# A change to a kernel

A Trainium2 kernel in raw Bass. Each change is traced through the code before it is run; then its result is given, and at the end why.

## The inputs

From the reference program:

~~~python
D_MODEL = 1024
BATCH = 1
SEQ = 512
DEPTH = 4
N_MIXERS = 3
HEAD_DIM = 64
N_HEADS = D_MODEL // HEAD_DIM
Q_BLOCK = 128
NSA_KV_GROUPS = 4
NSA_CMP_LEN = 32
NSA_CMP_STRIDE = 16
NSA_CMP_HIDDEN = 256
NSA_SEL_LEN = 64
NSA_TOP_N = 16
NSA_WINDOW = 512
NSA_IN_DIM = N_HEADS * HEAD_DIM + 6 * NSA_KV_GROUPS * HEAD_DIM + 3 * N_HEADS
SB_IN_DIM = 3 * N_HEADS * HEAD_DIM
SWA_KV_HEADS = 2
SWA_WINDOW = 128
SWA_IN_DIM = (N_HEADS + 2 * SWA_KV_HEADS) * HEAD_DIM
D_FF = 2816
CONV_WIDTH = 3
RMS_EPS = 1e-6
NEG_INF = -1e30
SEL_FORCE = 1e4
N_NSA_LAYERS = (DEPTH + 2) // 3
N_SB_LAYERS = (DEPTH + 1) // 3
N_SWA_LAYERS = DEPTH // 3
kernel_name = "hybrid_nsa_stickbreak_swasink_convffn"
_drawn_inputs = setup_inputs
def setup_inputs(seed: int = 0) -> dict:
    key = jax.random.key(seed)
    ks = jax.random.split(key, 20)
    f32 = jnp.float32
    hd = N_HEADS * HEAD_DIM
    def nrm(k, shape, fan_in):
        return jax.random.normal(k, shape, f32) * fan_in ** -0.5
    return {
        'x': jax.random.normal(ks[0], (BATCH, SEQ, D_MODEL), f32),
        'norm_g': 1.0 + 0.1 * jax.random.normal(ks[1], (DEPTH, 4, D_MODEL), f32),
        'nsa_w_in': nrm(ks[2], (N_NSA_LAYERS, D_MODEL, NSA_IN_DIM), D_MODEL),
        'nsa_cmp_pos': 0.1 * jax.random.normal(ks[3], (N_NSA_LAYERS, 2, NSA_CMP_LEN, HEAD_DIM), f32),
        'nsa_cmp_w1': nrm(ks[4], (N_NSA_LAYERS, 2, NSA_CMP_LEN * HEAD_DIM, NSA_CMP_HIDDEN), NSA_CMP_LEN * HEAD_DIM),
        'nsa_cmp_w2': nrm(ks[5], (N_NSA_LAYERS, 2, NSA_CMP_HIDDEN, HEAD_DIM), NSA_CMP_HIDDEN),
        'nsa_w_out': nrm(ks[6], (N_NSA_LAYERS, hd, D_MODEL), hd),
        'sb_w_in': nrm(ks[7], (N_SB_LAYERS, D_MODEL, SB_IN_DIM), D_MODEL),
        'sb_w_out': nrm(ks[8], (N_SB_LAYERS, hd, D_MODEL), hd),
        'swa_w_in': nrm(ks[9], (N_SWA_LAYERS, D_MODEL, SWA_IN_DIM), D_MODEL),
        'swa_sinks': 0.5 * jax.random.normal(ks[10], (N_SWA_LAYERS, N_HEADS), f32),
        'swa_w_out': nrm(ks[11], (N_SWA_LAYERS, hd, D_MODEL), hd),
        'ffn_w_up': nrm(ks[12], (DEPTH, D_MODEL, 2 * D_FF), D_MODEL),
        'ffn_conv_w': nrm(ks[13], (DEPTH, CONV_WIDTH, 2 * D_FF), CONV_WIDTH),
        'ffn_conv_b': 0.02 * jax.random.normal(ks[14], (DEPTH, 2 * D_FF), f32),
        'ffn_w_down': nrm(ks[15], (DEPTH, D_FF, D_MODEL), D_FF),
    }
def setup_inputs(seed=0):
    import zlib
    import numpy as np
    out = dict(_drawn_inputs(seed))
    spreads = {}
    factors = {}
    for name, (base, spread) in spreads.items():
        noise = np.random.default_rng([zlib.crc32(name.encode()), seed]).standard_normal(out[name].shape)
        drawn = base * np.exp(spread * noise) if base else spread * noise
        out[name] = jnp.asarray(drawn.astype(out[name].dtype))
    for name, factor in factors.items():
        out[name] = (out[name] * factor).astype(out[name].dtype)
    return out
~~~

## The kernel

This version passes the check below. Parts that the changes do not touch are left out, as marked.

~~~python
from contextlib import ExitStack
import numpy as np
import concourse.bass as bass
from concourse import mybir
F32 = mybir.dt.float32
F32R = mybir.dt.float32r
ALU = mybir.AluOpType
ACT = mybir.ActivationFunctionType
AX_X = mybir.AxisListType.X
P = 128
D = 1024
# ... lines 12 to 17 stand in the diff
G = 4
R = H // G
SG = 2
DFF = 2816
FC = DFF // P
CMP_LEN, CMP_STRIDE, CMP_HID = 32, 16, 256
# ... lines 24 to 29 left out
RING = 4
AHEAD = 3
UP_PANELS = FC // 2
UP_UNITS = 4 * UP_PANELS
DOWN_UNITS = FC
OUT_UNITS = 2 * DC // 2
# ... lines 36 to 42 left out
class Marks:
    def __init__(self, sem, start=0):
        self.sem, self.n, self.off, self.first = sem, start, None, start
    def then(self, ins):
        ins.then_inc(self.sem, 1)
        self.n += 1
        return self.n if self.off is None else self.off + self.n
# ... lines 50 to 59 left out
        self.kinds = kinds
        self.mix_u, self.out_u, self.up_u, self.down_u = [], [], [], []
        self.mix_p, self.out_p, self.up_p, self.down_p = [], [], [], []
# ... lines 63 to 79 left out
def hybrid_layers(nc, ins, out, kinds=KIND):
    plan = Plan(kinds)
    base0 = (nc.sbuf_base + 63) // 64 * 64
    with ExitStack() as ctx:
        def sem(name):
            return ctx.enter_context(nc.semaphore(name))
        K = 1024
        A_ = 96 * K
        T_ = 184 * K
        class Space:
            def __init__(self, start, end):
                self.at, self.end = start, end
            def __call__(self, name, shape, dt):
                size = int(np.prod(shape[1:])) * (2 if dt == mybir.dt.bfloat16 else 4)
                t = nc.alloc_sbuf_tensor_at(name, shape, dt, offset=base0 + self.at)
                self.at += (size + 31) // 32 * 32
                assert self.at <= self.end, (name, self.at, self.end)
                return t
        fixed = Space(0, A_)
        h = fixed("h", [P, DC, T], F32)
        xh = fixed("xh", [P, DC, T], F32R)
        xl = fixed("xl", [P, DC, T], F32R)
        w_raw = fixed("w_raw", [P, RING, 1024], F32)
        w_hi = fixed("w_hi", [P, RING, 1024], F32R)
        w_lo = fixed("w_lo", [P, RING, 1024], F32R)
        small = Space(T_, 208 * K - 128)
        ones = small("ones", [P, P], F32)
        norm_g = small("norm_g", [P, DEPTH * 4, DC], F32)
# ... lines 108 to 113 stand in the diff
        ffn_t = Space(t_start, t_start + 16 * K + 256)
        ident = Space(t_start + 16 * K + 256, small.end)("ident", [P, P], F32)
        xo = ffn_t("xo", [P, 4, T + 2], F32)
        cv = ffn_t("cv", [P, 4, T], F32)
        norm_t = Space(t_start, small.end)
        sq = norm_t("sq", [P, 4, T], F32)
        ss = norm_t("ss", [P, T], F32)
        rn = norm_t("rn", [P, T], F32)
        dh = norm_t("dh", [P, 2, T], F32)
# ... lines 123 to 130 stand in the diff
        x_landed = [sem(f"x_landed{k}") for k in range(DC // 2)]
        raw_landed = [sem(f"raw_landed{k}") for k in range(RING)]
        hi_done = sem("hi_done")
        split_done = sem("split_done")
        bank_done = sem("bank_done")
        units_done = sem("units_done")
        evac_v = sem("evac_v")
        evac_s = sem("evac_s")
        ones_set = sem("ones_set")
        v_chain = sem("v_chain")
        s_chain = sem("s_chain")
        g_chain = sem("g_chain")
        sq_done = sem("sq_done")
# ... lines 144 to 151 stand in the diff
        sqh_done = sem("sqh_done")
        ssh_done = sem("ssh_done")
        rsum_done = sem("rsum_done")
        rsum_read = sem("rsum_read")
        rb_done = sem("rb_done")
        zeros_set = sem("zeros_set")
# ... lines 158 to 166 left out
        for kind in kinds:
# ... lines 168 to 170 left out
        def panel_free(pe, p, i=None, step=0):
            if p >= 2:
                pe.wait_ge(evac_v, at(i, step, v_after[p - 1]))
                if s_after[p - 1]:
                    pe.wait_ge(evac_s, s_after[p - 1])
        def bank(p, o):
            return psum[:, 4 * (p % 2) + o, :]
        def load_unit(sp, src, u, i=None):
            if u >= RING or i is not None:
                sp.wait_ge(split_done, at(i, 4, u - RING + 1))
            sp.dma_start(w_raw[:, u % RING, :], src).then_inc(raw_landed[u % RING], 16)
# ... lines 182 to 192 left out
        def split_hi(act, u, i=None):
            if u >= plan.units:
                return
            act.wait_ge(raw_landed[u % RING], at(i, 16, 16 * (u // RING + 1)))
            if u >= RING or i is not None:
                act.wait_ge(units_done, at(i, 4, u - RING + 1))
            nc.scalar.activation(w_hi[:, u % RING, :], w_raw[:, u % RING, :], ACT.Copy).then_inc(hi_done, 1)
        def split_lo(dve, u, i=None):
            if u >= plan.units:
                return
            dve.wait_ge(hi_done, at(i, 4, u + 1))
            nc.vector.tensor_tensor(w_lo[:, u % RING, :], w_raw[:, u % RING, :],
                                    w_hi[:, u % RING, :].bitcast(F32), ALU.subtract).then_inc(split_done, 1)
# ... lines 206 to 223 left out
        def unit_products(pe, p, u, xhi, xlo, first, last, i=None, between=None):
            pe.wait_ge(split_done, at(i, 4, u + 1))
            unit_matmuls(p, u, xhi, xlo, first, last, last, between)
        def unit_matmuls(p, u, xhi, xlo, first, last, by_bank, between=None):
            wh = w_hi[:, u % RING, :].rearrange("p (k o c) -> p k o c", k=2, c=P)
            wl = w_lo[:, u % RING, :].rearrange("p (k o c) -> p k o c", k=2, c=P)
            order = [(k, o) for o in range(4) for k in range(2)] if by_bank else [(k, o) for k in range(2) for o in range(4)]
            for k, o in order:
                if between and k == 0:
                    between(o)
                nc.tensor.matmul(bank(p, o), wh[:, k, o, :], xhi(k), start=(first and k == 0), stop=False)
                nc.tensor.matmul(bank(p, o), wl[:, k, o, :], xhi(k), start=False, stop=False)
                mm = nc.tensor.matmul(bank(p, o), wh[:, k, o, :], xlo(k), start=False, stop=(last and k == 1))
                if by_bank and k == 1 and o < 3:
                    mm.then_inc(bank_done, 1)
            mm.then_inc(units_done, 1)
        def first_panel(pe, p, u0, n):
            panel_free(pe, p)
            for j in range(4):
                u = u0 + j
                wh = w_hi[:, u % RING, :].rearrange("p (k o c) -> p k o c", k=2, c=P)
# ... lines 245 to 258 stand in the diff
            def sums_taken(o):
                if o == (2 if by_token else 3):
                    pe.wait_ge(rsum_read, n + 1)
            for j in range(4):
                pe.wait_ge(split_done, u0 + j + 1)
                unit_matmuls(p, u0 + j, lambda k: xh[:, 2 * j + k, :], lambda k: xl[:, 2 * j + k, :], j == 0, j == 3,
                             False) if j else first_by_bank(p, u0, sums_taken)
        def first_by_bank(p, u, before):
            wh = w_hi[:, u % RING, :].rearrange("p (k o c) -> p k o c", k=2, c=P)
            wl = w_lo[:, u % RING, :].rearrange("p (k o c) -> p k o c", k=2, c=P)
            for o in range(4):
                before(o)
                for k in range(2):
                    nc.tensor.matmul(bank(p, o), wh[:, k, o, :], xh[:, k, :], start=(k == 0), stop=False)
                    nc.tensor.matmul(bank(p, o), wl[:, k, o, :], xh[:, k, :], start=False, stop=False)
                    mm = nc.tensor.matmul(bank(p, o), wh[:, k, o, :], xl[:, k, :], start=False, stop=False)
            mm.then_inc(units_done, 1)
        def x_panel(pe, p, u0, n, i=None, step=0, turn=4, ready=None, output=False, before=None, between=None):
            panel_free(pe, p, i, step)
            for j in range(4):
# ... lines 279 to 282 left out
                pe.wait_ge(split_done, at(i, turn, pe_u + 1))
                unit_matmuls(p, pe_u, lambda k: xh[:, 2 * j + k, :], lambda k: xl[:, 2 * j + k, :], j == 0, j == 3,
                             output and j == 3, between if j == 3 else None)
        def pe_rsum(pe, n, p, by_token):
            pe.wait_ge(ssh_done, 8 * (n + 1))
            panel_free(pe, p)
            mm = nc.tensor.matmul(bank(p, 3), ones[:], ss[:], start=True, stop=True)
            if by_token:
                for t in range(TC):
                    mm = nc.tensor.matmul(bank(p, 2)[:, t:t + 1], ss[:, t * P:(t + 1) * P], ones[:, 0:1],
                                          start=(t == 0), stop=(t == TC - 1), skip_group_check=True)
            mm.then_inc(rsum_done, 1)
# ... lines 295 to 303 stand in the diff
        def pe_post(pe, s, p, o):
# ... lines 305 to 330 stand in the diff
            m = ch.then(nc.gpsimd.tensor_tensor(ss[:], sq[:, 0, :], sq[:, 1, :], ALU.add))
            pool.wait_ge(sq_done, 8 * s + 3)
            pool.wait_ge(g_chain, m)
            m = ch.then(nc.gpsimd.tensor_tensor(ss[:], ss[:], sq[:, 2, :], ALU.add))
            pool.wait_ge(sq_done, 8 * s + 4)
# ... lines 336 to 345 stand in the diff
                                               xh[:, c, :].bitcast(F32), ALU.mult, ALU.subtract).then_inc(x_ready, 1)
            if u is None:
                for c in range(DC):
                    dve.wait_ge(x_landed[c // 2], 16)
                    low(c)
# ... lines 351 to 384 stand in the diff
            for c in range(2, DC):
                pool.wait_ge(sqh_done, 8 * (s + 1) + c + 1)
                pool.wait_ge(ssh_done, 8 * (s + 1) + c)
                nc.gpsimd.tensor_tensor(ss[:], ss[:], sq[:, c % 4, :], ALU.add).then_inc(ssh_done, 1)
        def pe_ffn(pe, l, n):
            u0, p0 = plan.up_u[l], plan.up_p[l]
# ... lines 391 to 397 left out
            for half in range(2):
                d0, p = plan.down_u[l] + FC // 2 * half, plan.down_p[l] + half
                s = 2 * l + 1 if kinds[0] else l
                panel_free(pe, p)
                turns = (FC // 2 - 2) // 4
                def down_unit(k, i=None):
                    pe.wait_ge(a_ready, at(i, 8, FC * l + 2 * k + 2))
# ... lines 405 to 415 left out
        def act_ffn_panel(act, l, p, i, steps):
# ... lines 417 to 419 left out
            if 0 in steps:
                if i is None or p == 0:
                    act.wait_ge(conv_landed, 32 * (l + 1))
                for q in (0, 1, 2, 3):
# ... lines 424 to 426 left out
                    nc.scalar.activation(cv[:, o, :], xo[:, o, 2:T + 2], ACT.Identity, bias=conv_b[:, bass.ds(cc, 1)],
                                         scale=conv_w[:, 2, bass.ds(cc, 1)]).then_inc(tap_done, 1)
# ... lines 429 to 432 left out
            if 2 in steps:
                for a in range(2):
                    act.wait_ge(prod_done, n2 + (a + 1))
                    nc.scalar.activation(ah[:, bass.ds(col + a, 1), :], cv[:, 2 + a, :], ACT.Copy).then_inc(ah_done, 1)
        def dve_ffn_panel(dve, ch, l, p, i, steps):
# ... lines 438 to 441 left out
            if 0 in steps:
                dve.wait_ge(units_done, at(i, 8, plan.up_u[l] + 4 * (p + 1)))
                if l or p:
                    dve.wait_ge(conv_done, n4)
                for q in range(4):
# ... lines 447 to 449 left out
                    nc.vector.tensor_tensor(xo[:, o, 2:T + 2], bank(pp, o), rb[:], ALU.mult).then_inc(xo_done, 1)
                dve.wait_ge(xo_done, n4 + 4)
                dve.sem_inc(evac_v, 1)
            for a in range(2):
                if 1 + a in steps:
# ... lines 455 to 460 left out
                    for o, m in zip((a, 2 + a), marks):
                        cc = col + (a + FC * (o // 2))
                        dve.wait_ge(v_chain, m)
                        nc.vector.scalar_tensor_tensor(
                            cv[:, o, :], xo[:, o, 0:T], conv_w[:, 0, bass.ds(cc, 1)], cv[:, o, :], ALU.mult, ALU.add).then_inc(conv_done, 1)
# ... lines 466 to 470 left out
        def pool_ffn(pool, l):
            with pool.Fori(0, UP_PANELS) as i:
                for a in range(2):
                    pool.wait_ge(silu_done, i * 2 + (2 * UP_PANELS * l + a + 1))
                    pool.wait_ge(conv_done, i * 4 + (4 * UP_PANELS * l + 2 * a + 2))
                    nc.gpsimd.tensor_tensor(cv[:, 2 + a, :], cv[:, a, :], cv[:, 2 + a, :], ALU.mult).then_inc(prod_done, 1)
        def act_ffn(act, ch, l, n, s):
# ... lines 478 to 490 left out
            d0 = plan.down_u[l]
# ... lines 492 to 496 left out
        def split_hi8(act, u, i):
            act.wait_ge(raw_landed[u % RING], i * 32 + 16 * (u // RING + 1))
            act.wait_ge(units_done, i * 8 + (u - RING + 1))
            nc.scalar.activation(w_hi[:, u % RING, :], w_raw[:, u % RING, :], ACT.Copy).then_inc(hi_done, 1)
        def split_lo8(dve, u, i):
            dve.wait_ge(hi_done, i * 8 + (u + 1))
            nc.vector.tensor_tensor(w_lo[:, u % RING, :], w_raw[:, u % RING, :],
                                    w_hi[:, u % RING, :].bitcast(F32), ALU.subtract).then_inc(split_done, 1)
        def dve_ffn(dve, ch, l, n, s):
            u0 = plan.up_u[l]
# ... lines 507 to 512 left out
            with dve.Fori(0, (UP_PANELS - 1) // 2) as i:
                ch.enter(i, 8)
                for k in range(2):
                    for j in range(4):
                        c = u0 + 4 * (k + 1) + j + AHEAD
                        split_lo8(dve, c, i)
                        dve_ffn_panel(dve, ch, l, k, i, (j,))
            ch.leave((UP_PANELS - 1) // 2)
# ... lines 521 to 530 stand in the diff
        slopes = tail(2048, "slopes", [P, H])
        sinks = tail(2112, "sinks", [P, H])
        mins = tail(2176, "mins", [P, 32])
        rsums = tail(2304, "rsums", [P, 32])
        coef = tail(2432, "coef", [P, 2, TC])
        esink = tail(2720, "esink", [P, 2, TC])
        neg_sinks = tail(2752, "neg_sinks", [P, H])
        soft = Space(t_start, t_start + 16 * K + 256)
# ... lines 539 to 542 left out
        stats = Space(tb_at, soft.end)("stats", [P, 4, TC, H], F32)
        ns = Space(A_, T_)
# ... lines 545 to 662 left out
        def sp_mixer(sp, l, kind):
# ... lines 664 to 667 left out
            if l:
                sp.wait_ge(units_done, plan.mix_u[l])
            if kind == "nsa":
                for dst, src in ((gw, "nsa_gw"), (w2k, "nsa_w2k"), (w2v, "nsa_w2v"), (pos, "nsa_pos")):
                    sp.dma_start(dst[:], ins[src][j]).then_inc(mix_landed, 16)
                for dst, src in ((dcm, "dcm"), (seen, "seen"), (dist, "dist"), (slopes, "slopes"), (sinks, "sinks")):
                    sp.dma_start(dst[:], ins[src]).then_inc(mix_landed, 16)
# ... lines 675 to 685 left out
        def kv_panel(pe, p, us, js=range(4)):
            if 0 in js:
                panel_free(pe, p)
            for j in js:
                u = us[j]
                pe.wait_ge(split_done, u + 1)
                wh = w_hi[:, u % RING, :].rearrange("p (k c) -> p k c", k=2)
                wl = w_lo[:, u % RING, :].rearrange("p (k c) -> p k c", k=2)
                for k in range(2):
# ... lines 695 to 698 left out
                    for t in range(TC):
                        tok = slice(t * P, (t + 1) * P)
                        mm = three(bank(p, 2 + t // 2)[:, 256 * (t % 2):256 * (t % 2) + 256], xh[:, c, tok], xl[:, c, tok],
                                   wh[:, k, 256:512], wl[:, k, 256:512], c == 0 and t % 2 == 0, c == DC - 1,
                                   skip_group_check=True)
                mm.then_inc(units_done, 1)
        def act_k(act, l, b, c0, n_o, rep=1):
            for o in range(n_o):
                act.wait_ge(kt_done, kc_before[l] + c0 + o + 1)
                for a in range(2):
                    g = 2 * o + a
                    src = ktmp[64 * a:64 * a + 64, o, :].unsqueeze(1).to_broadcast([64, rep, T])
                    for e in (a, 1 - a):
                        nc.scalar.activation(kh[b][64 * e:64 * e + 64, g * rep:(g + 1) * rep, :], src, ACT.Copy).then_inc(kh_done, 1)
        def dve_k_low(dve, ch, l, b, c0, n_o, rep=1):
# ... lines 714 to 757 left out
        def heads_loop(engine, ahead, turn, late=None):
# ... lines 759 to 764 left out
        def pe_attention(pe, l, kind):
# ... lines 766 to 784 left out
            def turn(it, more):
# ... lines 786 to 793 left out
                def values(s):
# ... lines 795 to 799 left out
                    for j in range(nk):
                        mm = nc.tensor.matmul(psum[:, 6 + job % 2, i * DH:(i + 1) * DH], pt[:, s % 2, j * P:(j + 1) * P],
                                              vt[b][:, k0 + j, bass.ds(it * DH, DH)], start=(j == 0), stop=(j == nk - 1),
                                              skip_group_check=True)
# ... lines 804 to 816 left out
        def dve_attention(dve, ch, l, kind, late=None):
# ... lines 818 to 826 left out
            def biased(it, s):
# ... lines 828 to 835 left out
                bias = tb[:, r % 2, T - nk * P:T] if kind == "nsa" else tb[:, r % 2, 2 * P - nk * P:2 * P]
                c = 4 * job + i
                dve.sem_inc(v_passed, 1)
                x = nc.vector.tensor_tensor_reduce(out=sp_[:, s % 4, 0:nk * P], in0=psum[:, s % 4, 0:nk * P], in1=bias,
                                                   scale=1.0, scalar=3e38, op0=ALU.add, op1=ALU.min,
# ... lines 841 to 850 left out
            def turn(it, more):
                def output(job, steps):
# ... lines 853 to 868 left out
                    if 3 in steps:
# ... lines 870 to 873 left out
                        if kind == "nsa":
                            dve.wait_ge(oa_done, it * (n // 4) + (OM_FREE + oa0 + job - 1))
                            nc.vector.tensor_tensor(om[:, job % 2, :, :], bk, bc, ALU.mult).then_inc(om_done, 1)
                        else:
                            nc.vector.tensor_tensor(ot[:, :, bass.ds((it * R + r) * DH, DH)], bk, bc, ALU.mult).then_inc(om_done, 1)
# ... lines 879 to 911 left out
        def act_attention(act, l, kind, late=None):
# ... lines 913 to 916 left out
            def queries(it, r):
# ... lines 918 to 921 left out
                nc.scalar.activation(qs[s_, r % 2, :], qt[s_, bass.ds(it * 2 + r // 2, 1), :], ACT.Copy).then_inc(qh_done, 1)
            def turn(it, more):
                def exps(s):
# ... lines 925 to 931 left out
                    nc.scalar.activation(sp_[:, s % 4, 0:nk * P], sp_[:, s % 4, 0:nk * P], ACT.Exp, scale=-1.0,
                                         bias=mins[:, c:c + 1], accum_out=rsums[:, c:c + 1]).then_inc(exp_done, 1)
                    if kind == "swa" and i == 0:
                        act.wait_ge(om_done, it * (n // 4) + (OM_FREE + j0 + job - 1))
                        nc.scalar.activation(esink[:, job % 2, :], mins[:, 4 * job:4 * job + 4], ACT.Exp, scale=1.0,
                                             bias=esink_bias(it, r)).then_inc(es_done, 1)
                def copy(s):
# ... lines 939 to 941 left out
                    nc.scalar.activation(pt[:, 1, 0:nk * P], psum[:, 5, 0:nk * P], ACT.Copy).then_inc(pts_done, 1)
# ... lines 943 to 957 left out
        def pool_attention(pool, l, kind):
# ... lines 959 to 962 left out
            def table(it, r):
                if r >= 2:
                    pool.wait_ge(sm_done, it * n + (s0 + 4 * nb * (r - 1)))
                pool.sem_inc(g_passed, 1)
                nc.gpsimd.tensor_tensor(tb[:, r % 2, 0:w], dist[:, 0:w],
                                        slopes[:, bass.ds(it * R + r, 1)].to_broadcast([P, w]), ALU.mult).then_inc(tb_done, 1)
            def turn(it, more):
                def add(job):
# ... lines 971 to 975 left out
                    pool.sem_inc(g_passed, 1)
                    nc.gpsimd.tensor_tensor(dst, dst, om[:, job % 2, :, :], ALU.add).then_inc(oa_done, 1)
# ... lines 978 to 995 left out
        def act_turn_o(act, l, p):
            for c in range(DC):
                act.wait_ge(ott_done, 8 * l + c + 1)
                nc.scalar.activation(xh[:, c, :], bank(p + 1, c % 4), ACT.Copy).then_inc(oh_done, 1)
        def dve_turn_o(dve, l, p):
            for c in range(DC):
                dve.wait_ge(oh_done, 8 * l + c + 1)
                nc.vector.tensor_tensor(xl[:, c, :], bank(p + 1, c % 4), xh[:, c, :].bitcast(F32), ALU.subtract).then_inc(o_ready, 1)
        def pe_out(pe, l, src):
            p, u = plan.out_p[l], plan.out_u[l]
            def turn_next(j):
                if j in (1, 2):
                    pe_turn_o(pe, l, src, p, (2 * j + 2, 2 * j + 3))
            pe_turn_o(pe, l, src, p, range(4))
# ... lines 1010 to 1012 left out
        def act_out(act, l):
            u = plan.out_u[l]
            split_his(act, u, 6)
            act_squares(act, 2 * l, 0, plan.out_p[l], u + 4)
            split_his(act, u + 6, 2)
            act_squares(act, 2 * l, 1, plan.out_p[l] + 1, u + 8)
            split_hi(act, u + 8 + AHEAD)
# ... lines 1020 to 1029 stand in the diff
            first_panel(pe, p0, u0, n)
            pe_rsum(pe, n, p0 + 1, True)
            after_rsum(pe, p0 + 1, u0 + 4, n, True)
            panel_free(pe, A)
            pe.wait_ge(gw_ready, k + 1)
            for c in range(DC):
                mm = three(bank(A, 3)[0:48, :], gwh[:, c, :], gwl[:, c, :], xh[:, c, :], xl[:, c, :], c == 0, c == DC - 1)
            mm.then_inc(gate_sum, 1)
            def hidden(j):
# ... lines 1039 to 1041 left out
                pe.wait_ge(split_done, u + 1)
                for q in range(4):
                    m, cols = 4 * (j % 4) + q, slice(CMP_HID * q, CMP_HID * (q + 1))
# ... lines 1045 to 1048 left out
            def queries(j):
# ... lines 1050 to 1052 left out
                pe.wait_ge(split_done, u + 1)
# ... lines 1054 to 1058 left out
            def cmp_scores(half):
                for i in (2 * half, 2 * half + 1):
                    for hp in range(H // 2):
                        mm = nc.tensor.matmul(bank(C, i)[:, 2 * NB * hp:2 * NB * (hp + 1)], qt[:, hp, i * P:(i + 1) * P],
                                              ck[:, 2 * hp // R, :, :].rearrange("p a n -> p (a n)"), start=True, stop=True,
                                              skip_group_check=True)
# ... lines 1065 to 1139 left out
        def act_nsa(act, ch, l):
# ... lines 1141 to 1144 left out
            nc.scalar.activation(gwh[:], gw[:], ACT.Copy).then_inc(gw_hi, 1)
            split_his(act, u0 + 4, 2)
            for c in range(2):
                act.wait_ge(xcf_done, 2 * k + c + 1)
                nc.scalar.activation(xch[c][:], xcf[c][:], ACT.Copy).then_inc(xch_done, 1)
# ... lines 1150 to 1153 left out
            act.wait_ge(s_chain, m)
            act.sem_inc(gates_done, 1)
# ... lines 1156 to 1159 left out
            act.wait_ge(s_chain, m)
            act.sem_inc(evac_s, 1)
            act.sem_inc(hb_done, 1)
            nc.scalar.preload_act_table_set(LN_EXP)
            split_his(act, u0 + 19, 5)
            def exps(half):
                act.wait_ge(ca_done, 2 * k + half + 1)
                v = sp_[:, 2 * half:2 * half + 2, :]
                nc.scalar.activation(v, v, ACT.Exp, scale=-1.0).then_inc(ce_done, 1)
            def mixed(i):
# ... lines 1170 to 1172 left out
                act.wait_ge(s_chain, m)
                act.sem_inc(co_ready, 1)
# ... lines 1175 to 1188 left out
        def dve_nsa(dve, ch, l):
# ... lines 1190 to 1207 left out
            for c in range(2):
                for g in range(G):
                    for half in range(2):
                        src = strided(u2, c, g, 8 * half)
# ... lines 1212 to 1343 left out
        def act_swa(act, ch, l):
# ... lines 1345 to 1349 left out
            for t in range(TC):
                for g in range(SG):
                    src = bank(p0 + 1, 1)[:, t * P + g * DH:t * P + (g + 1) * DH]
# ... lines 1353 to 1459 left out
        def act_sb(act, ch, l):
# ... lines 1461 to 1464 left out
            def values(half):
                act.wait_ge(units_done, u0 + 20 + 4 * half)
                for t in range(TC):
                    m = ch.then(nc.scalar.activation(sv_t[:, t, 512 * half:512 * half + 512], bank(p0 + 4 + half, t), ACT.Copy,
                                                     scale=rt[:, t:t + 1]))
                act.wait_ge(s_chain, m)
                act.sem_inc(evac_s, 1)
                act.sem_inc(v_ready, 1)
# ... lines 1473 to 1476 left out
            def sigmoids(s):
# ... lines 1478 to 1480 left out
                nc.scalar.activation(keep[:, s % 4, :], psum[:, s % 4, :], ACT.Sigmoid, scale=-1.0).then_inc(keep_done, 1)
# ... lines 1482 to 1484 left out
            def copy(s):
# ... lines 1486 to 1488 left out
                nc.scalar.activation(wt[:, s % 4, :], psum[:, 4 + s % 2, :], ACT.Copy).then_inc(wt_done, 1)
            def output(c):
                act.wait_ge(spv_done, n0 + 10 * (c // 2) + 9 + c % 2)
                pair = so_t[:, :, 4 * (c // 2) * DH:4 * (c // 2 + 1) * DH].rearrange("p t (e q d) -> p e q t d", e=2, q=2)
                nc.scalar.activation(pair[:, :, c % 2, :, :], psum[:, 6 + c % 2, :].rearrange("p (e t d) -> p e t d", e=2, d=DH),
                                     ACT.Copy).then_inc(so_done, 1)
# ... lines 1495 to 1512 left out
        def dve_sb(dve, ch, l):
# ... lines 1514 to 1527 left out
            def sticks(s):
                buf, parts = left[2 * (0, 1, 0, 1, 2)[s // 2 % 5] + s % 2], sb_tile(s)
                dve.wait_ge(keep_done, n0 + s + 1)
                for q, (e, i, at_) in enumerate(parts):
                    n = (i + 1) * P
                    lo = at_ + q
# ... lines 1534 to 1536 left out
                dve.wait_ge(v_chain, m)
# ... lines 1538 to 1561 left out
        def _(sp):
            sp.dma_start(norm_g[:], ins["norm_g"]).then_inc(consts_landed, 16)
            sp.dma_start(ident[:], ins["ident"]).then_inc(consts_landed, 16)
            for k in range(DC // 2):
                sp.dma_start(h[:, 2 * k:2 * k + 2, :], ins["x"][:, 2 * k:2 * k + 2, :]).then_inc(x_landed[k], 16)
# ... lines 1567 to 1577 left out
            last = per * len(kinds) - 1
            for c in range(DC):
                sp.wait_ge(h_done, 8 * last + c + 1)
                sp.dma_start(out[:, c, :], h[:, c, :]).then_inc(out_landed, 16)
            sp.wait_ge(out_landed, 16 * DC)
        @block.tensor
        def _(pe):
            pe.sem_inc(pv_done, 1)
            pe.wait_ge(ones_set, 1)
# ... lines 1587 to 1591 left out
        def _(act):
            ch = Marks(s_chain)
            nc.scalar.preload_act_table_set(LN_EXP)
            act.wait_ge(ones_set, 1)
            act.wait_ge(consts_landed, 32)
            act_update(act, -1, 0, True)
            for l, kind in enumerate(kinds):
                last = l == len(kinds) - 1
                if kind:
                    act_mixer(act, ch, l, kind)
                    act_rn(act, ch, 2 * l, plan.out_p[l] + 1)
                    act_update(act, 2 * l, 4 * l + 2)
                s = per * l + per - 1
                act_ffn(act, ch, l, s, s)
                act_rn(act, ch, s, plan.down_p[l] + 1)
                if not last:
                    act_update(act, s, 4 * l + 4)
        @block.vector
        def _(dve):
# ... lines 1611 to 1626 stand in the diff
            pool.sem_inc(oa_done, OM_FREE)
            pool_h_squares(pool, -1)
            for l, kind in enumerate(kinds):
                last = l == len(kinds) - 1
                if kind:
                    pool_mixer(pool, ch, l, kind)
# ... lines 1633 to 1637 left out
                if not last:
# ... lines 1639 to 1642 left out
def layout(x, norm_g, nsa_w_in, nsa_cmp_pos, nsa_cmp_w1, nsa_cmp_w2, nsa_w_out, sb_w_in, sb_w_out,
# ... lines 1644 to 1692 left out
def kernel(**inputs):
# ... lines 1694 to 1699 left out
    ins = {k: nc.dram_tensor(k, v.shape, mybir.dt.from_np(v.dtype), kind="ExternalInput").ap() for k, v in arrays.items()}
# ... lines 1701 to 1705 left out
~~~

## The check

Each version is built for the chip and then run in the instruction-level simulator with its race detector on. The run must end, and the outputs must be finite and agree with the reference within bounds. A version can fail by a data race, a semaphore race, a deadlock, NaN or inf, wrong values, a read of memory that it has not written, or a refusal by the build. The simulator fills memory that was never written with NaN and refuses most reads of bytes that still belong to an earlier tile.

## Change 1, to the kernel above

~~~diff
--- before.py
+++ after.py
@@ -12,6 +12,7 @@
 T = 512
 DC = D // P
 TC = T // P
+TH = T // 2
 DEPTH = 4
 H = 16
 DH = 64
@@ -108,6 +109,7 @@
         conv_w = small("conv_w", [P, 3, 2 * FC], F32)
         conv_b = small("conv_b", [P, 2 * FC], F32)
         eps = small("eps", [P, 1], F32)
+        gg = small("gg", [P, 2 * DEPTH - 1], F32)
         rt = small("rt", [P, TC], F32)
         rb = small("rb", [P, T], F32)
         t_start = small.at
@@ -123,8 +125,8 @@
         arena = Space(A_, T_)
         ah = arena("ah", [P, FC, T], F32R)
         al = arena("al", [P, FC, T], F32R)
-        mix_u = Space(A_, T_)("mix_u", [P, DC, T], F32)
-        ffn_u = Space(16 * K, 32 * K)("ffn_u", [P, DC, T], F32)
+        mix_u = Space(A_, T_)("mix_u", [P, 4, T], F32)
+        ffn_u = Space(24 * K, 32 * K)("ffn_u", [P, 4, T], F32)
         psum = ctx.enter_context(nc.psum_tensor("psum", [P, 8, 512], F32))
         consts_landed = sem("consts_landed")
         conv_landed = sem("conv_landed")
@@ -144,8 +146,11 @@
         ss_done = sem("ss_done")
         ssum_done = sem("ssum_done")
         r_done = sem("r_done")
+        sqa_done = sem("sqa_done")
+        hg_done = sem("hg_done")
+        xa_done = sem("xa_done")
+        gg_done = sem("gg_done")
         u_done = sem("u_done")
-        dh_done = sem("dh_done")
         h_done = sem("h_done")
         xh_done = sem("xh_done")
         x_ready = sem("x_ready")
@@ -245,14 +250,24 @@
                 wl = w_lo[:, u % RING, :].rearrange("p (k o c) -> p k o c", k=2, c=P)
                 for k in range(2):
                     c = 2 * j + k
-                    pe.wait_ge(xh_done, 8 * n + c + 1)
-                    pe.wait_ge(split_done, u + 1)
-                    for o in range(4):
-                        nc.tensor.matmul(bank(p, o), wh[:, k, o, :], xh[:, c, :], start=(c == 0), stop=False)
-                        nc.tensor.matmul(bank(p, o), wl[:, k, o, :], xh[:, c, :], start=False, stop=False)
+                    parts = [(0, T)] if c or n == 0 else [(0, TH), (TH, T)]
+                    for lo, hi in parts:
+                        if hi < T:
+                            pe.wait_ge(xa_done, n)
+                        else:
+                            pe.wait_ge(xh_done, 8 * n + c + 1)
+                        pe.wait_ge(split_done, u + 1)
+                        for o in range(4):
+                            if o == 3 and hi < T:
+                                pe.wait_ge(r_done, 2 * n)
+                            nc.tensor.matmul(bank(p, o)[:, lo:hi], wh[:, k, o, :], xh[:, c, lo:hi], start=(c == 0 and lo == 0), stop=False,
+                                             skip_group_check=True)
+                            nc.tensor.matmul(bank(p, o)[:, lo:hi], wl[:, k, o, :], xh[:, c, lo:hi], start=False, stop=False,
+                                             skip_group_check=True)
                     pe.wait_ge(x_ready, 8 * n + c + 1)
                     for o in range(4):
-                        mm = nc.tensor.matmul(bank(p, o), wh[:, k, o, :], xl[:, c, :], start=False, stop=(c == DC - 1))
+                        mm = nc.tensor.matmul(bank(p, o), wh[:, k, o, :], xl[:, c, :], start=False, stop=(c == DC - 1),
+                                              skip_group_check=True)
                 mm.then_inc(units_done, 1)
         def after_rsum(pe, p, u0, n, by_token):
             panel_free(pe, p)
@@ -295,9 +310,9 @@
         def act_rb(act, ch, n, p, by_token):
             act.wait_ge(rsum_done, n + 1)
             if by_token:
-                act.wait_ge(s_chain, ch.then(nc.scalar.activation(rt[:], bank(p, 2)[:, 0:TC], ACT.Ln, bias=eps[:], scale=1.0 / D)))
+                act.wait_ge(s_chain, ch.then(nc.scalar.activation(rt[:], bank(p, 2)[:, 0:TC], ACT.Ln, bias=eps[:])))
                 nc.scalar.activation(rt[:], rt[:], ACT.Exp, scale=-0.5)
-            a = nc.scalar.activation(rb[:], bank(p, 3), ACT.Ln, bias=eps[:], scale=1.0 / D)
+            a = nc.scalar.activation(rb[:], bank(p, 3), ACT.Ln, bias=eps[:])
             a.then_inc(rsum_read, 1)
             act.wait_ge(rsum_read, n + 1)
             nc.scalar.activation(rb[:], rb[:], ACT.Exp, scale=-0.5).then_inc(rb_done, 1)
@@ -305,26 +320,39 @@
             if o == 2:
                 panel_free(pe, p + 1)
                 pe.wait_ge(ss_done, s + 1)
-                nc.tensor.matmul(bank(p + 1, 3), ones[:], ss[:], start=True, stop=False)
+                for a in range(2):
+                    nc.tensor.matmul(mean_half(p, a), ones[:], ss[:, TH * a:TH * a + TH], start=True, stop=False)
             for c in ((), (), (0,), (1,), (2, 3))[o]:
-                pe.wait_ge(sq_done, 8 * s + 5 + c)
-                mm = nc.tensor.matmul(bank(p + 1, 3), ones[:], sq[:, c, :], start=False, stop=(c == 3))
-            if o == 4:
-                mm.then_inc(ssum_done, 1)
+                for a in range(2):
+                    if c == 3 and a == 0:
+                        pe.wait_ge(sqa_done, s + 1)
+                    else:
+                        pe.wait_ge(sq_done, 8 * s + 5 + c)
+                    mm = nc.tensor.matmul(mean_half(p, a), ones[:], sq[:, c, TH * a:TH * a + TH], start=False, stop=(c == 3))
+                    if c == 3:
+                        mm.then_inc(ssum_done, 1)
+        def mean_half(p, a):
+            return bank(p + 1, 2 + a)[:, 0:TH]
         def act_squares(act, s, half, p, u_end):
             if half:
                 act.wait_ge(ss_done, s + 1)
+                if s < 2 * len(kinds) - 1:
+                    nc.scalar.activation(dh[:, 1, :], h[:, 0, :], ACT.Copy, scale=norm_g[:, 2 * s + 2, 0:1]).then_inc(hg_done, 1)
             for o in range(4):
                 if o < 3:
                     act.wait_ge(bank_done, 6 * s + 3 * half + o + 1)
                 else:
                     act.wait_ge(units_done, u_end)
-                nc.scalar.activation(sq[:, o, :], bank(p, o), ACT.Square).then_inc(sq_done, 1)
-        def dve_take_u(dve, s, p, half, u):
+                if half and o == 3:
+                    nc.scalar.activation(sq[:, 3, 0:TH], bank(p, 3)[:, 0:TH], ACT.Square).then_inc(sqa_done, 1)
+                    nc.scalar.activation(sq[:, 3, TH:T], bank(p, 3)[:, TH:T], ACT.Square).then_inc(sq_done, 1)
+                else:
+                    nc.scalar.activation(sq[:, o, :], bank(p, o), ACT.Square).then_inc(sq_done, 1)
+        def dve_take_u(dve, s, p, u):
             for o in range(4):
-                dve.wait_ge(sq_done, 8 * s + 4 * half + o + 1)
-                nc.vector.tensor_copy(u[:, 4 * half + o, :], bank(p, o)).then_inc(u_done, 1)
-            dve.wait_ge(u_done, 8 * s + 4 * half + 4)
+                dve.wait_ge(sq_done, 8 * s + o + 1)
+                nc.vector.tensor_copy(u[:, o, :], bank(p, o)).then_inc(u_done, 1)
+            dve.wait_ge(u_done, 4 * s + 4)
             dve.sem_inc(evac_v, 1)
         def pool_sum_squares(pool, ch, s):
             pool.wait_ge(sq_done, 8 * s + 2)
@@ -336,10 +364,12 @@
             pool.wait_ge(g_chain, m)
             nc.gpsimd.tensor_tensor(ss[:], ss[:], sq[:, 3, :], ALU.add).then_inc(ss_done, 1)
         def act_rn(act, ch, s, p):
-            act.wait_ge(ssum_done, s + 1)
-            act.wait_ge(s_chain, ch.then(nc.scalar.activation(rn[:], bank(p + 1, 3), ACT.Ln, bias=eps[:], scale=1.0 / D)))
-            nc.scalar.activation(rn[:], rn[:], ACT.Exp, scale=-0.5).then_inc(r_done, 1)
-        def dve_update(dve, s, u, g_post, g_pre):
+            for a in range(2):
+                half = slice(TH * a, TH * a + TH)
+                act.wait_ge(ssum_done, 2 * s + a + 1)
+                act.wait_ge(s_chain, ch.then(nc.scalar.activation(rn[:, half], mean_half(p, a), ACT.Ln, bias=eps[:])))
+                nc.scalar.activation(rn[:, half], rn[:, half], ACT.Exp, scale=-0.5).then_inc(r_done, 1)
+        def dve_update(dve, ch, s, u, p, u_split, g_post, g_pre):
             def low(c):
                 dve.wait_ge(xh_done, 8 * (s + 1) + c + 1)
                 nc.vector.scalar_tensor_tensor(xl[:, c, :], h[:, c, :], norm_g[:, g_pre, c:c + 1],
@@ -351,34 +381,71 @@
                     if c % 2:
                         split_lo(dve, c // 2)
                 return
-            dve.wait_ge(r_done, s + 1)
-            for c in range(DC):
-                if c >= 2:
-                    dve.wait_ge(h_done, 8 * s + c - 1)
-                nc.vector.scalar_tensor_tensor(dh[:, c % 2, :], u[:, c, :], norm_g[:, g_post, c:c + 1],
-                                               rn[:], ALU.mult, ALU.mult).then_inc(dh_done, 1)
-                if c and g_pre is not None:
-                    dve.wait_ge(h_done, 8 * s + c)
-                    low(c - 1)
-                dve.wait_ge(dh_done, 8 * s + c + 1)
-                nc.vector.tensor_tensor(h[:, c, :], h[:, c, :], dh[:, c % 2, :], ALU.add).then_inc(h_done, 1)
-            if g_pre is not None:
+            def update(c):
+                if c < 4:
+                    src, d = u[:, c, :], dh[:, c % 2, :]
+                else:
+                    src = d = bank(p, c - 4)
+                dve.wait_ge(v_chain, ch.then(nc.vector.scalar_tensor_tensor(d, src, norm_g[:, g_post, c:c + 1], rn[:], ALU.mult, ALU.mult)))
+                nc.vector.tensor_tensor(h[:, c, :], h[:, c, :], d, ALU.add).then_inc(h_done, 1)
+            for a in range(2):
+                half = slice(TH * a, TH * a + TH)
+                dve.wait_ge(r_done, 2 * s + a + 1)
+                if g_pre is not None:
+                    dve.wait_ge(v_chain, ch.then(nc.vector.scalar_tensor_tensor(dh[:, 0, half], u[:, 0, half], gg[:, s:s + 1], rn[:, half],
+                                                                                ALU.mult, ALU.mult)))
+                    dve.wait_ge(hg_done, s + 1)
+                    x = nc.vector.tensor_tensor(xh[:, 0, half], dh[:, 0, half], dh[:, 1, half], ALU.add)
+                    if a == 0:
+                        x.then_inc(xa_done, 1)
+                    else:
+                        x.then_inc(xh_done, 1)
+            if g_pre is None:
+                for c in range(DC):
+                    if c >= 2:
+                        dve.wait_ge(h_done, 8 * s + c - 1)
+                    update(c)
                 dve.wait_ge(h_done, 8 * s + DC)
-                low(DC - 1)
+                dve.sem_inc(evac_v, 1)
+                return
+            dve.wait_ge(xh_done, 8 * (s + 1) + 1)
+            update(1)
+            update(0)
+            dve.wait_ge(h_done, 8 * s + 2)
+            low(0)
+            low(1)
+            for c in range(2, DC):
+                update(c)
+                if c == 4:
+                    split_lo(dve, u_split)
+                dve.wait_ge(h_done, 8 * s + c + 1)
+                low(c)
+            dve.sem_inc(evac_v, 1)
         def act_update(act, s, g_pre, first_units=False):
-            for c in range(DC):
-                if s < 0:
-                    act.wait_ge(x_landed[c // 2], 16)
-                else:
-                    act.wait_ge(h_done, 8 * s + c + 1)
+            def high(c):
                 nc.scalar.activation(xh[:, c, :], h[:, c, :], ACT.Copy, scale=norm_g[:, g_pre, c:c + 1]).then_inc(xh_done, 1)
+            def square(c):
                 if c >= 4:
                     act.wait_ge(ssh_done, 8 * (s + 1) + c - 3)
-                elif s >= 0:
-                    act.wait_ge(ssum_done, s + 1)
                 nc.scalar.activation(sq[:, c % 4, :], h[:, c, :], ACT.Square).then_inc(sqh_done, 1)
-                if first_units and c % 2:
-                    split_hi(act, c // 2)
+            if s < 0:
+                for c in range(DC):
+                    act.wait_ge(x_landed[c // 2], 16)
+                    high(c)
+                    square(c)
+                    if first_units and c % 2:
+                        split_hi(act, c // 2)
+                return
+            act.wait_ge(xh_done, 8 * (s + 1) + 1)
+            act.wait_ge(h_done, 8 * s + 1)
+            high(1)
+            act.wait_ge(h_done, 8 * s + 2)
+            square(0)
+            square(1)
+            for c in range(2, DC):
+                act.wait_ge(h_done, 8 * s + c + 1)
+                high(c)
+                square(c)
         def pool_h_squares(pool, s):
             pool.wait_ge(sqh_done, 8 * (s + 1) + 4)
             nc.gpsimd.tensor_tensor(ss[:], sq[:, 0, :], sq[:, 1, :], ALU.add).then_inc(ssh_done, 2)
@@ -521,10 +588,8 @@
             dve_ffn_panel(dve, ch, l, UP_PANELS - 1, None, (0, 1, 2, 3))
             d0 = plan.down_u[l]
             split_los(dve, d0, FC // 2 + 2)
-            dve_take_u(dve, s, plan.down_p[l], 0, ffn_u)
+            dve_take_u(dve, s, plan.down_p[l], ffn_u)
             split_los(dve, d0 + FC // 2 + 2, FC // 2 - 2)
-            dve_take_u(dve, s, plan.down_p[l] + 1, 1, ffn_u)
-            split_lo(dve, d0 + FC + AHEAD)
         def tail(off, name, shape, dt=F32):
             return Space(t_start + 16 * K + 256 + 512 + off, small.end)(name, shape, dt)
         dist = tail(0, "dist", [P, T])
@@ -1020,10 +1085,8 @@
         def dve_out(dve, l):
             u = plan.out_u[l]
             split_los(dve, u, 6)
-            dve_take_u(dve, 2 * l, plan.out_p[l], 0, mix_u)
+            dve_take_u(dve, 2 * l, plan.out_p[l], mix_u)
             split_los(dve, u + 6, 2)
-            dve_take_u(dve, 2 * l, plan.out_p[l] + 1, 1, mix_u)
-            split_lo(dve, u + 8 + AHEAD)
         def pe_nsa(pe, l):
             k, n, u0, p0 = nsa_before[l], 2 * l, plan.mix_u[l], plan.mix_p[l]
             A, B, S, C, W = p0 + 2, p0 + 3, p0 + 4, p0 + 5, p0 + 6
@@ -1611,16 +1674,20 @@
             ch = Marks(v_chain)
             dve.sem_inc(om_done, OM_FREE)
             nc.vector.memset(eps[:], EPS)
-            nc.vector.memset(ones[:], 1.0).then_inc(ones_set, 1)
-            dve_update(dve, -1, None, None, 0)
+            nc.vector.memset(ones[:], 1.0 / D).then_inc(ones_set, 1)
+            dve.wait_ge(consts_landed, 32)
+            nc.vector.tensor_tensor(gg[:], norm_g[:, 1:15:2, 0:1].rearrange("p s o -> p (s o)"),
+                                    norm_g[:, 2:16:2, 0:1].rearrange("p s o -> p (s o)"), ALU.mult).then_inc(gg_done, 1)
+            dve.wait_ge(gg_done, 1)
+            dve_update(dve, ch, -1, None, None, None, None, 0)
             for l, kind in enumerate(kinds):
                 last = l == len(kinds) - 1
                 if kind:
                     dve_mixer(dve, ch, l, kind)
-                    dve_update(dve, 2 * l, mix_u, 4 * l + 1, 4 * l + 2)
+                    dve_update(dve, ch, 2 * l, mix_u, plan.out_p[l] + 1, plan.up_u[l] + AHEAD, 4 * l + 1, 4 * l + 2)
                 s = per * l + per - 1
                 dve_ffn(dve, ch, l, s, s)
-                dve_update(dve, s, ffn_u, 4 * l + 3, None if last else 4 * l + 4)
+                dve_update(dve, ch, s, ffn_u, plan.down_p[l] + 1, plan.down_u[l] + FC + AHEAD, 4 * l + 3, None if last else 4 * l + 4)
         @block.gpsimd
         def _(pool):
             ch = Marks(g_chain)
~~~

### Trace

1. Hunks in order.
   - `TH`=256.
   - `gg` [P,7] is added to `small`.
   - `mix_u` and `ffn_u` shrink to 4 chunks, and `ffn_u` moves to 24K..32K.
   - Semaphores `sqa_done`, `hg_done`, `xa_done`, `gg_done` come in; `dh_done` goes.
   - `first_panel` splits chunk 0 into token halves.
   - `act_rb` drops `scale=1.0 / D`.
   - `pe_post` puts the mean in banks 2 and 3 of panel p+1.
   - `act_squares` writes h0·g into `dh[:, 1]` and halves the last square.
   - `dve_take_u` copies only half 0.
   - `act_rn` works by halves.
   - `dve_update` writes xh chunk 0 and updates chunks 4..7 in PSUM.
   - `act_update` is reordered.
   - The half-1 takes and their `split_lo` leave `dve_ffn` and `dve_out`.
   - `ones` becomes 1/D, `gg` is computed, and the calls pass new arguments.

2. Space in `small`, which has 24·1024−128 = 24448 bytes. ones 512, norm_g 512, conv_w 528→544, conv_b 176→192, eps 32, gg 28→32, rt 32, rb 2048: t_start is at 3904. `ident` ends at 3904+16640+512 = 21056. `neg_sinks` ends at 21056+2752+64 = 23872. That leaves 576 bytes. `norm_t` needs 16K exactly. It fits.

3. Does `ffn_u` at 24K..32K clash with xh? h is 0..16K and xh 16K..32K, so u[c] is xh chunk 4+c. DVE writes xh[0] at 16K..18K while u is live: disjoint. ACT `high(4)` overwrites u[0] after h_done 8s+5, when updates 1,0,2,3,4 are done, so u[0..3] have been read. `high(1..3)` write 18K..24K. Filling u comes after the down half-0 squares, long after the up panels' xh reads. Clear.

4. Is `dh[:, 1]` safe to write early? It lies at 14K..16K of the scratch, over cv. ACT writes it after ss_done s+1, which needs half-0 squares, hence the half-0 down products. Those waited for a_ready up to FC·l+22 (k=10), so cv has been consumed. The previous update's last dh[1] read was update(3), and ACT saw all eight h_done. In a mixer the output products of half 0 precede it, so the attention has ended; the exact readers of the soft buffers are left out.

5. Values of chunk 0. For s=2l the pre gain is 4l+2 = 2s+2; for s=2l+1 it is 4l+4 = 2s+2. gg column s is norm_g[1+2s]·norm_g[2+2s], and slices 1:15:2 and 2:16:2 both have 7 entries. So xh0 = h·g + u·gpost·gpre·rn. `low(0)` forms h·g−xh from the updated h, so the rounding difference lands in xl. hg_done runs 1..7 for s=0..6; s=7 is excluded on ACT and g_pre is None on DVE. Counts agree. DVE overwrites h[0] only after hg_done.

6. Same-engine chains on DVE. gg is followed by a wait on gg_done. dh0 half → v_chain wait → add into xh. Both halves are finished by the wait xh_done 8(s+1)+1, then update(1) overwrites dh1 and update(0) dh0. update(2) follows h_done 8s+2, and update(3) follows h_done 8s+3. In the last update, c=2 waits h_done 8s+1, so dh0's reader is done. Each product is waited on v_chain before the h add.

7. h_done order: 8s+1 belongs to chunk 1 and 8s+2 to chunk 0. ACT does `high(1)` at 8s+1 and squares at 8s+2. From c=2 the index is c+1 again. xh_done: the first is DVE's; ACT waits for it before `high(1)`, and DVE had earlier waited on all ACT increments through `low(7)`. So no wait can be met by another engine's increment out of turn.

8. PSUM mean. For s=0 `act_rn` gets p=out_p+1, so means are in the parity of out_p+2, banks 2 and 3. Could PE overwrite them before ACT reads? For n=1, s=0: part (0,256) waits xa_done 1, which DVE gives after r_done 1, so bank 2 has been read. Bank 3 waits r_done 2. Part (256,512) waits xh_done 9. Closed by `pe.wait_ge(r_done, 2 * n)`.

9. Written-bits in `first_panel`. start=True on columns 0:256 clears the whole bank's bits, as the Trainium skill's PSUM page states, and writes the left half; wl adds. The right half with start=False finds clear bits and overwrites, then wl adds. xl and chunks 1..7 add over all 512. For n=0 the single part starts normally. The two mean groups use separate banks, each with its own start. Correct sums.

10. In-place PSUM update: `src = d = bank(p, c - 4)`, fp32, one PSUM input, rn in SBUF: legal on VectorE. ACT's squares of those banks ended before ssum_done and so before r_done. Does PE touch this parity early? `pe_rsum` and the following panel call `panel_free`; evac_v for this panel now comes at the end of `dve_update`, after h_done 8s+8. Its count is still one per panel. `pe_post` needs only the half-0 release, still given by `dve_take_u`. No conflict.

11. Deadlock question: unit up_u+3 is now split at c==4. PE's first panel needs it only for j=3. ACT issued its split_hi before `act_rn`, waiting on the last output unit. DVE reaches c==4 with ACT highs 1..3 and no PE first-panel dependency. ACT `square(4)` waits ssh_done from Pool, itself fed by squares 0..3. The cycle does not form. The last layer skips a unit that `plan.units` already refused.

12. Removed waits: ACT squares formerly waited ssum_done s+1. Now xh_done 8(s+1)+1 implies r_done 2s+2 and so both mean groups. rn's rewrite follows all h_done of the last update. xh0 and xl rewrites follow ssum_done, whose first half needs sqa_done, and that needs units_done u_end, so the output products have read them. u_done: 4 per s, wait 4s+4, right.

13. Is 1/D consistent? Post mean, rsum and the by-token column all use `ones`, and all three Ln calls drop the scale. 1/1024 is an exact power of two. Any other use of `ones` would sit in omitted lines. In `pe_post`, c=3 waits sqa_done for a=0 and sq_done 8s+8 for a=1; two ssum_done per s match 2s+a+1.

14. Weighing: no fault found. The riskiest new access is the first panel's early writes over the mean banks, closed by xa_done and `pe.wait_ge(r_done, 2 * n)`; next is the late release of the PSUM half, closed by the h_done wait before `dve.sem_inc(evac_v, 1)`. Residual doubt lies in omitted mixers and the builder's view of the strided `gg` operand. The forecast is a pass.

Verdict before the run: it passes the check (chance of passing: 84 in 100).

### Result

The version passed the check. It also gave the right result on a Trainium2 chip.

## Why change 1 passed

A near version failed with a data race:

~~~text
PsumBankConflict: PSUM bank conflict (core 0): PE WRITE(psum) and the earlier Activation READ(psum) both use PSUM bank 2, partitions 0-31, and nothing orders them: the earlier instruction is Activation instruction #332 and engine PE is only synchronized with Activation instructions through #331.
Prior Instruction I-14411 : ACT Activation wait:S[ssum_done]>=2 out=[dt.float32@rn_68_set+256:[[512, 128], [1, 256]]] in=[dt.float32@psum_set+1024:[[4096, 128], [1, 256]], dt.float32@eps_59_set:[[1, 128], [1, 1]], 1, 0] func=ActivationFunctionType.Ln  update:S[s_chain]++1
[cut]
~~~

From that version to this one:

~~~diff
--- before.py
+++ after.py
@@ -126,6 +126,6 @@
         ah = arena("ah", [P, FC, T], F32R)
         al = arena("al", [P, FC, T], F32R)
-        mix_u = Space(A_, T_)("mix_u", [P, DC, T], F32)
-        ffn_u = Space(16 * K, 32 * K)("ffn_u", [P, DC, T], F32)
+        mix_u = Space(A_, T_)("mix_u", [P, 4, T], F32)
+        ffn_u = Space(24 * K, 32 * K)("ffn_u", [P, 4, T], F32)
         psum = ctx.enter_context(nc.psum_tensor("psum", [P, 8, 512], F32))
         consts_landed = sem("consts_landed")
@@ -259,4 +259,6 @@
                         pe.wait_ge(split_done, u + 1)
                         for o in range(4):
+                            if o == 3 and hi < T:
+                                pe.wait_ge(r_done, 2 * n)
                             nc.tensor.matmul(bank(p, o)[:, lo:hi], wh[:, k, o, :], xh[:, c, lo:hi], start=(c == 0 and lo == 0), stop=False,
                                              skip_group_check=True)
@@ -331,5 +333,5 @@
                         mm.then_inc(ssum_done, 1)
         def mean_half(p, a):
-            return bank(p + 1, 3 - a)[:, 0:TH]
+            return bank(p + 1, 2 + a)[:, 0:TH]
         def act_squares(act, s, half, p, u_end):
             if half:
~~~

The easiest place to break is the start of `first_panel`, which now writes token columns 0 to 255 before the post-norm has read all its means. For n=1 the mean groups lie in banks 2 and 3 of that same parity.

The early part waits `pe.wait_ge(xa_done, n)`. DVE gives that after `r_done` 2s+1, so only half 0's Ln and Exp are known to be done. With `return bank(p + 1, 2 + a)[:, 0:TH]`, half 0 is in bank 2 and is already read. Half 1 is in bank 3, and `pe.wait_ge(r_done, 2 * n)` comes before the first write of `bank(p, 3)`.

The near version had `3 - a`, with half 1 in bank 2, and no wait at `o == 3`. Its message names this: the Ln waits `ssum_done`>=2, writes rn+256 and reads psum+1024, the start of bank 2 at 512 fp32 per bank. PE writes bank 2 and is synchronized with Activation only through #331, while the reader is #332. The PE instruction is not named; it is likely the `o == 2` product of the early part.

The deciding rule is that two engines on one PSUM bank and quadrant must be ordered. The PSUM page of the Trainium skill states it and the message enforces it. The code supplies the order.

The trace in hindsight. Step 8 decided it: for n=1, `xa_done` 1 covers bank 2, and `r_done` 2 covers bank 3 before its first write. The space sum 3904, 21056, 23872 with 576 bytes left holds, as do the seven `gg` columns and seven `hg_done` increments. Step 4 left the attention readers open and step 13 left other uses of `ones` open. Step 10 leans on the unprinted `v_after` table, and step 11 on `act_ffn` lines left out for the down case. The pass settles these for the simulator, along with the builder's view of the strided `gg` operand. The chip run gave the right result too.

To carry over. When a consumer is released after only half of a statistic has been read from PSUM, check which bank holds the other half, and that the consumer's first write to that bank waits for the second read.
